# A change to a kernel

A Trainium2 kernel in Tile. Each change is traced through the code before it is run; then its result is given, and at the end why.

## The inputs

From the reference program:

~~~python
D_MODEL = 2048
BATCH = 1
SEQ = 256
DEPTH = 1
N_MEM = 256
NORM_EPS = 1e-6
SSD_WIDTH = D_MODEL // 2
SSD_HEAD_DIM = 64
SSD_HEADS = SSD_WIDTH // SSD_HEAD_DIM
SSD_GROUPS = 2
SSD_HEADS_PER_GROUP = SSD_HEADS // SSD_GROUPS
SSD_STATE = 128
SSD_CONV = 4
SSD_CHUNK = 128
SSD_CONV_DIM = SSD_WIDTH + 2 * SSD_GROUPS * SSD_STATE
SSD_IN = SSD_WIDTH + SSD_CONV_DIM + SSD_HEADS
RWKV_WIDTH = D_MODEL - SSD_WIDTH
RWKV_HEAD_DIM = 64
RWKV_HEADS = RWKV_WIDTH // RWKV_HEAD_DIM
RWKV_DECAY_RANK = 96
RWKV_AAA_RANK = 96
RWKV_GATE_RANK = 256
RWKV_IN = 3 * RWKV_WIDTH + RWKV_DECAY_RANK + RWKV_AAA_RANK + RWKV_GATE_RANK
RWKV_LN_EPS = 64e-5
MIX_WIDTH = SSD_WIDTH + RWKV_WIDTH
D_IN = SSD_IN + RWKV_IN
XATTN_HEADS = 4
XATTN_HEAD_DIM = D_MODEL // XATTN_HEADS
D_FF = 4 * D_MODEL
N_Q_HEADS = 16
N_KV_HEADS = 2
HEAD_DIM = 64
Q_PER_KV = N_Q_HEADS // N_KV_HEADS
WINDOW = 128
BLOCK = 128
ATTN_WIDTH = N_Q_HEADS * HEAD_DIM
KV_WIDTH = N_KV_HEADS * HEAD_DIM
SSM_GROUP = 16
def setup_inputs(seed=0):
    out = dict(first_inputs(seed))
    for name, value in second_inputs(seed + 1).items():
        if name != "x":
            out[name + "_2"] = value
    return out
def setup_inputs(seed=0):
    import zlib
    import numpy as np
    out = dict(_drawn_inputs(seed))
    spreads = {}
    factors = {'ssd_conv_b': 5.883,
     'ssd_norm_g': 4.377,
     'rwkv_w2': 6.392,
     'rwkv_a0': 3.647,
     'rwkv_k_k': 4.021,
     'rwkv_k_a': 2.707,
     'rwkv_ln_w': 7.649,
     'rwkv_ln_b': 8.0,
     'norm_x_g': 8.0,
     'norm_mem_g': 8.0,
     'norm_ffn_g': 2.973,
     'attn_norm_g_2': 6.805,
     'b_in_2': 4.392,
     'attn_sinks_2': 17.051,
     'ssm_a_re_2': 64.0,
     'ssm_a_im_2': 30.192,
     'ssm_log_dt_2': 37.48,
     'ssm_b_re_2': 41.376,
     'ssm_b_im_2': 46.216,
     'ssm_c_re_2': 42.456,
     'ssm_c_im_2': 42.584,
     'b_glu_2': 8.0,
     'ffn_norm_g_2': 3.642,
     'conv_b_2': 5.382,
     'final_norm_g_2': 7.755}
    for name, (base, spread) in spreads.items():
        noise = np.random.default_rng([zlib.crc32(name.encode()), seed]).standard_normal(out[name].shape)
        drawn = base * np.exp(spread * noise) if base else spread * noise
        out[name] = __import__('jax').numpy.asarray(drawn.astype(out[name].dtype))
    for name, factor in factors.items():
        out[name] = (out[name] * factor).astype(out[name].dtype)
    return out
~~~

## The kernel

This version passes the check below. Parts that the changes do not touch are left out, as marked.

~~~python
import math
from contextlib import ExitStack
import numpy as np
import concourse.bass as bass
import concourse.tile as tile
from concourse import mybir
from concourse._compat import with_exitstack
F32 = mybir.dt.float32
F32R = mybir.dt.float32r
I32 = mybir.dt.int32
AF = mybir.ActivationFunctionType
ALU = mybir.AluOpType
AX = mybir.AxisListType
P = 128
S = 256
# ... lines 16 to 94 left out
def _consts():
    i = np.arange(P)
    cc = {}
# ... lines 98 to 108 left out
    cc["nslope"] = np.tile(-slopes[None, :], (P, 1))
# ... lines 110 to 116 left out
def host(inputs):
# ... lines 118 to 169 left out
    vec.update(
# ... lines 171 to 177 left out
        ssm_d=_cols(sq["ssm_d_2"]), b_glu=_cols(np.concatenate(bgl)),
# ... lines 179 to 189 left out
    bl = np.zeros((2, P, 4, P), np.float32)
    cl = np.zeros((2, P, 16, 32), np.float32)
    for r, (bn, cn) in enumerate((("ssm_b_re_2", "ssm_c_re_2"), ("ssm_b_im_2", "ssm_c_im_2"))):
        bb, cc = sq[bn], sq[cn]
        for gg in range(32):
            i, e = gg // 2, gg % 2
            bl[r, 32 * (i % 4) + 16 * e:32 * (i % 4) + 16 * e + 16, i // 4, 64 * e:64 * e + 64] = bb[gg].T
            cl[r, 64 * e:64 * e + 64, i, 16 * e:16 * e + 16] = cc[gg].T
    out["s5b"] = np.ascontiguousarray(bl.transpose(1, 0, 2, 3)).reshape(P, -1)
# ... lines 199 to 243 left out
class Net:
    def __init__(self, ctx, tc, io):
# ... lines 246 to 261 left out
        for name, blocks in SEQ:
            allb = _blocks(WIDTHS[name], KDIM[name])[0]
            for b in blocks:
                width, us = allb[b]
                for c0, n, off in us:
                    self.units.append((name, b, width, c0, n, off))
        self.sides, self.nside, self.busy = [], 0, {}
        self.ncell = 0
        self.R, self.C, self.outs = Rows(self), Rows(self), 0
    def banks(self, n, phase):
        if phase != "a":
# ... lines 273 to 279 stand in the diff
        return self.mp.tile([P, S], F32, tag="g", name=name)
    def tm(self, name):
        return self.tp.tile([P, S], F32, tag="tm", name=name, bufs=NTM)
    def t(self, name, dt=F32, shape=(P, S)):
        return self.tp.tile(list(shape), dt, tag="t", name=name)
    def t2(self, name):
        return self.t2p.tile([P, 512], F32, tag="t2", name=name)
    def pair(self, pl, name, dt=F32):
        return pl.tile([P, 2, S], dt, tag="p", name=name)
    def small(self, name, n, kind="s"):
# ... lines 290 to 295 stand in the diff
        return self.tt(o, a, b, ALU.mult, e)
    def add(self, o, a, b, e=None):
        return self.tt(o, a, b, ALU.add, e)
    def sub(self, o, a, b, e=None):
        return self.tt(o, a, b, ALU.subtract, e)
    def stt(self, o, a, s, b, op0, op1):
        return self.nc.vector.scalar_tensor_tensor(o, a, s, b, op0=op0, op1=op1)
    def ts(self, o, a, s1, s2, op0, op1=ALU.bypass, e=None):
        return (e or self.nc.vector).tensor_scalar(o, a, s1, s2, op0=op0, op1=op1)
    def act(self, o, a, f, **k):
        return self.nc.scalar.activation(o, a, f, **k)
    def split(self, src, name, scale=None, pools=None):
# ... lines 308 to 310 left out
        else:
            out = self.pair(pools, name, F32R)
            hi, lo = out[:, 0], out[:, 1]
        if scale is None:
            self.act(hi, src, AF.Copy)
            self.sub(lo, src, hi.bitcast(F32))
        else:
# ... lines 318 to 323 stand in the diff
        mt, keep = self.meter, self.meter.t
        if force and self.sides:
            mt.clk["pe"] = max(mt.now(), min(e[0] for e in self.sides))
        for e in list(self.sides):
# ... lines 328 to 347 left out
            raw = self.rawp.tile([P, 1024], F32, tag="raw", name=f"raw_{dn}_{db}_{dc}")
# ... lines 349 to 357 left out
    def prep(self, between=None):
# ... lines 359 to 363 left out
        raw = self.raws.pop(self.nunit)[:, :m * width]
        wh = self.whp.tile([P, 1024], F32R, tag="wh", name=f"wh_{name}_{b}_{c0}")[:, :m * width]
        wl = self.wlp.tile([P, 1024], F32R, tag="wl", name=f"wl_{name}_{b}_{c0}")[:, :m * width]
        for a, e in self.pieces(self.nunit, m, width):
            self.nc.scalar.copy(wh[:, a:e], raw[:, a:e])
            self.sub(wl[:, a:e], raw[:, a:e], wh[:, a:e].bitcast(F32))
# ... lines 370 to 373 left out
        self.ready.append((name, b, c0, m, v(wh), v(wl), self.meter.t))
    def gemm(self, name, acts, evac, blocks=None, moving_w=False, hook=None):
# ... lines 376 to 379 left out
        for blk in (range(len(widths)) if blocks is None else blocks):
# ... lines 381 to 384 left out
            pss = [self.mmp.tile([P, 512], F32, tag="mm", name=f"mm_{name}_{blk}_{i}") for i in range(nt)]
            for c in range(0, nk, 1024 // width):
# ... lines 387 to 389 left out
                for n in range(nt):
                    s = slice(n * P, (n + 1) * P)
                    for k in range(m):
                        while acts[c + k] is None:
                            self.step(True)
                        pair = not isinstance(acts[c + k], tuple)
                        hi, lo = (acts[c + k][:, 0], acts[c + k][:, 1]) if pair else acts[c + k]
                        first, last = c + k == 0, c + k == nk - 1
# ... lines 398 to 400 left out
                        else:
                            o = pss[n][:, :S]
                            if pair and wide:
                                both = acts[c + k].rearrange("p a n -> p (a n)")
                                ops = ((pss[n], wh[:, k, s], both), (o, wl[:, k, s], hi))
                                if last:
# ... lines 407 to 409 left out
                        for q, (o, a, b) in enumerate(ops):
                            nc.tensor.matmul(o, a, b, start=first and q == 0, stop=last and q == len(ops) - 1)
                    mt.t = mt.now()
                    if c0 + m == nk:
                        if moving_w:
                            evac(blk, n, pss[n])
                        else:
                            o = pss[n][:, :S]
                            if wide:
                                f = self.tm(f"fold{name}{base + n}")
                                self.act(f, pss[n][:, S:], AF.Copy)
# ... lines 421 to 444 left out
    def col_sums(self, acc, name, pt=None):
        pt = self.pst(name) if pt is None else pt
# ... lines 447 to 451 left out
    def bcast(self, col, name, pt=None):
        pt = self.pst(name) if pt is None else pt
        for c in range(2):
            self.nc.tensor.matmul(pt[:, c * P:(c + 1) * P], col[:, c:c + 1].broadcast_to((P, P)), self.ident,
                                  start=True, stop=True)
        return pt[:, :S]
    def rms_col(self, acc, n, eps, name, pt=None, e=None):
        kind = "s" if pt is None else "n"
        pt = self.col_sums(acc, name + "ss") if pt is None else self.col_sums(acc, name, pt)
# ... lines 461 to 463 left out
    def norm_rows(self, acc, n, eps, name, wait=1):
        for _ in range(wait):
            yield
        pt = self.pst(name + "ss") if name == "in" else self.mmp.tile([P, 512], F32, tag="mm", name=name + "ss")
# ... lines 468 to 470 left out
        self.R[name] = self.row(self.C[name], "row_" + name, pt[:, S:])
        yield
    def row(self, col, name, pt=None):
        r = self.rowp.tile([P, S], F32, tag="row", name=name)
        self.act(r, self.bcast(col, name + "b", pt), AF.Copy)
        return r
    def v(self, name, i=0, n=1):
        o = VOFF[name] + i
        return self.vec[:, o:o + n]
    def c(self, name, a=0, b=None):
        o = COFF[name]
        return self.cst[:, o + a:o + (CONSTS[name].shape[1] if b is None else b)]
    def shift_mix(self, ut, mu, i, out, rows=P):
        self.act(out, ut[:rows, 4:260], AF.Copy, scale=self.half["1-" + mu][:rows, i:i + 1])
        self.stt(out, ut[:rows, 3:259], self.v(mu, i)[:rows], out, ALU.mult, ALU.add)
# ... lines 486 to 490 left out
    def rwkv_prep(self, i, ur, uk, uv, qd):
        nc = self.nc
        st = qd[i] = {}
# ... lines 494 to 504 left out
        pt = self.pst(f"wa{i}")
        for a, x in enumerate((self.th, self.pa)):
# ... lines 507 to 519 left out
        sc = self.scp.tile([P, 1], F32, tag="sc", name=f"sc{i}")
        self.sub(sc, cs[:, 0, 64:65], cs[:, 0, 128:129])
        self.sub(sc, sc, cs[:, 1, 64:65])
# ... lines 523 to 526 left out
        self.act(sc, sc, AF.Exp, scale=K0 / 2)
        kq = self.t(f"kq{i}")
        self.act(kq, k, AF.Square, scale=self.v("k_k", i))
        ka, be, al, rh = (self.g(f"{n}{i}") for n in ("ka", "be", "al", "rh"))
        w = lambda a: a.rearrange("p (c t) -> p c t", c=2)
        self.stt(w(al), w(k), self.v("k_k", i), e1[:, :, :P], ALU.mult, ALU.mult)
        self.stt(be, ic, 1.0, e2, ALU.add, ALU.mult)
        self.stt(be, k, self.v("k_k", i), be, ALU.mult, ALU.mult)
        k2 = self.t(f"k2{i}")
        self.ts(k2, ic, -1.0, self.half["k_a"][:, i:i + 1], ALU.add, ALU.mult)
        self.stt(k2, k2, 1.0, k, ALU.add, ALU.mult)
        yield
        pt = self.pst(f"ss{i}")
        for c in range(2):
            nc.tensor.matmul(pt[:, 2 * c:2 * c + 2], kq[:, c * P:(c + 1) * P], self.c("bone2"), start=True, stop=True)
        nn = self.nnp.tile([P, 4], F32, tag="nn", name=f"nn{i}")
        self.ts(nn, pt[:, 0:4], 1e-24, -2.0, ALU.max, ALU.mult)
        nc.vector.reciprocal(nn, nn)
        self.mul(ka, k2, e2)
        self.mul(w(rh), w(r), e1[:, :, 1:])
        q = self.t(f"q{i}")
        self.stt(q, r, self.v("r_k", i), k2, ALU.mult, ALU.mult)
        qh, ql = self.halves(self.t(f"qh{i}", F32R), self.t(f"ql{i}", F32R), q)
        yield
        pb = self.pst(f"pb{i}")
        nc.tensor.matmul(pb[:, :S], self.bones, qh, start=True, stop=False)
        nc.tensor.matmul(pb[:, :S], self.bones, ql, start=False, stop=True)
        bon = self.g(f"bon{i}")
        self.mul(bon, pb[:, :S], v)
        vt = self.g(f"vt{i}")
        for c in range(2):
            nc.tensor.transpose(pb[:, S + c * P:S + (c + 1) * P], v[:, c * P:(c + 1) * P], self.ident)
# ... lines 559 to 573 stand in the diff
        nc = self.nc
        gp = nc.gpsimd
        iv = lambda n: self.ivp.tile([P, 1024], F32, tag="iv", name=f"{n}{qn}")
        Dt = iv("D")
        gp.memset(Dt, 0.0)
        d3 = Dt.rearrange("p (c h) -> p c h", h=32)
        for i in (2 * qn, 2 * qn + 1):
            for h in range(2):
                for q in range(4):
                    s = slice(32 * q, 32 * q + 32)
                    o = (i % 2) * 4 + 2 * h
                    gp.tensor_copy(d3[s, :, o:o + 2].rearrange("p c h -> p h c"),
                                   qd[i]["ga"][h].rearrange("p (c t) -> p c t", c=2)[s, :, 32 * q:32 * q + 32])
# ... lines 587 to 591 left out
        T = self.ivp.tile([P, 256], F32, tag="ivt", name=f"T{qn}", bufs=1)
        nc.sync.dma_start(W, self.io["eye32"])
        w3 = W.rearrange("p (c i) -> p c i", i=32)
        for k in range(31, 0, -1):
            n = 32 - k
            t3 = T[:, :n * k].rearrange("p (c i) -> p c i", i=k)
            self.mul(t3, L[:, 32 * k:32 * k + k].unsqueeze(1).broadcast_to((P, n, k)),
                     w3[:, k:, k:k + 1].broadcast_to((P, n, k)), gp)
# ... lines 600 to 604 left out
        qd["wc"] = Wc.rearrange("p (c h) -> p c h", h=32)
    def rwkv_out(self, i, qd):
        nc = self.nc
        st = qd[i]
        ka, be, al, rh, vt, ga, nn, wc = (
            st["ka"], st["be"], st["al"], st["rh"], st["vt"], st["ga"], st["nn"], qd["wc"])
        hq = (i % 2) * 4
        yt = ka
        h64 = lambda h: slice(64 * h, 64 * h + 64)
        pt = self.pst(f"kt{i}")
        nc.tensor.transpose(pt[:, :P], ka[:, :P], self.ident)
        nc.tensor.transpose(pt[:, P:S], be[:, :P], self.ident)
        kbt = self.gp.tile([P, S], F32, tag="kb", name=f"kbt{i}", bufs=KB)
        self.act(kbt[:, :P], pt[:, :P], AF.Copy)
        self.mul(kbt[:, P:].rearrange("p (h j) -> p h j", h=2), pt[:, P:S].rearrange("p (h j) -> p h j", h=2),
                 nn[:, 0:2].unsqueeze(2).broadcast_to((P, 2, 64)))
        s0 = None
# ... lines 622 to 634 stand in the diff
            yield
            pt = self.pst(f"b{i}{c}")
            if c:
                nc.tensor.matmul(pt[:, :P], al[:, cc], s0, start=True, stop=False)
            for h in range(2):
                nc.tensor.matmul(pt[:, h64(h)], gks[h][:, P:2 * P], vt[:, c * P + 64 * h:c * P + 64 * h + 64],
                                 start=c == 0, stop=c == 0 or h == 1)
            b, z = be[:, cc], al[:, cc]
            self.act(b, pt[:, :P], AF.Copy)
            yield
            for q in range(4):
                rows = slice(32 * q, 32 * q + 32)
                if q:
                    pt = self.pst(f"c{i}{c}{q}")
                    for h in range(2):
                        nc.tensor.matmul(pt[rows, h64(h)], ga[h][:32 * q, c * P + 32 * q:c * P + 32 * q + 32],
                                         z[:32 * q, h64(h)], start=True, stop=True)
                    self.add(b[rows], b[rows], pt[rows, :P])
                    yield
                pt = self.pst(f"z{i}{c}{q}")
                for h in range(2):
                    nc.tensor.matmul(pt[rows, h64(h)], wc[rows, :, hq + 2 * h + c], b[rows, h64(h)], start=True, stop=True)
                nc.vector.tensor_copy(z[rows], pt[rows, :P])
# ... lines 658 to 670 stand in the diff
            for h in range(2):
                o = pt[:, h64(h)]
                nc.tensor.matmul(o, gks[h][:, :P], vt[:, c * P + 64 * h:c * P + 64 * h + 64], start=c == 0, stop=False)
                nc.tensor.matmul(o, gks[h][:, S:3 * P], z[:, h64(h)], start=False, stop=c == 0 or h == 1)
            self.act(yt[:, cc], pt[:, :P], AF.Copy)
            yield
        lo = kbt
# ... lines 678 to 692 left out
        pt = self.pst(f"yT{i}")
        for c in range(2):
            nc.tensor.transpose(pt[:, c * P:(c + 1) * P], yt[:, c * P:(c + 1) * P], self.ident)
        for a in range(2):
            self.hilo(pt[:, S:], [w[:, a * P:(a + 1) * P] for w in lws], self.pg[a], a == 0, a == 1)
        y3, bon = self.t(f"y3{i}"), st["bon"]
# ... lines 699 to 705 left out
    def ssd_conv(self, j, ps, rB):
# ... lines 707 to 710 left out
        for tap in (2, 1, 0):
            self.stt(y, ut[:, 1 + tap:257 + tap], w(tap), y, ALU.mult, ALU.add)
# ... lines 713 to 715 left out
    def silu2(self, o, y):
        self.act(o, y, AF.Tanh)
        self.stt(o, o, 1.0, y, ALU.add, ALU.mult)
    def ssd(self, u0):
        nc = self.nc
        s1 = self.ssdp
        sm = lambda n, k=32: s1.tile([P, k], F32, tag=n, name="ssd_" + n)
        pt = self.pst("dtT")
        for c in range(2):
            nc.tensor.transpose(pt[:, c * P:(c + 1) * P], u0[:, 4 + c * P:4 + (c + 1) * P], self.ident)
        x, e, s, s2, p, dt, da = (sm(n) for n in ("x", "e", "s", "s2", "p", "dt", "da"))
        c2 = lambda a: a.rearrange("p (c h) -> p c h", c=2)
        self.add(c2(x), pt.rearrange("p (c f) -> p c f", c=4)[:, 0:2, 96:112], self.v("dt_bias", 0, 16).unsqueeze(1).broadcast_to((P, 2, 16)))
# ... lines 729 to 735 left out
        for k in range(7, 0, -1):
            self.stt(p, p, 1.0 / (2 * k + 1), s2, ALU.add, ALU.mult)
        self.stt(p, p, 1.0, s, ALU.add, ALU.mult)
        self.ts(x, x, 0.0, None, ALU.max)
        self.stt(dt, p, 2.0, x, ALU.mult, ALU.add)
        a = sm("a", 16)
        self.act(a, self.v("a_log", 0, 16), AF.Exp)
        self.stt(c2(da), c2(dt), -1.0, a.unsqueeze(1).broadcast_to((P, 2, 16)), ALU.mult, ALU.mult)
        yield
        tri = self.c("mk", 0, P)
        pt = self.pst("cs")
        nc.tensor.matmul(pt[:, 0:32], tri, da, start=True, stop=True)
        nc.tensor.matmul(pt[:, 32:48], self.onesf, da[:, 0:16], start=True, stop=True)
        pcs, dte = sm("pcs"), sm("dte", 16)
        self.act(pcs, pt[:, 0:32], AF.Copy)
        self.sub(dte, pt[:, 32:48], pcs[:, 0:16])
        self.act(dte, dte, AF.Exp)
        yield
# ... lines 754 to 763 stand in the diff
        pt = self.pst("cb")
        for g in range(2):
            for c in range(2):
                s = slice(c * P, (c + 1) * P)
                nc.tensor.matmul(pt[:, (2 * g + c) * P:(2 * g + c + 1) * P], bT[g][:, s], cT[g][:, s], start=True, stop=True)
        cb = s1.tile([P, 4, P], F32, tag="cb", name="cbm")
        self.mul(cb, pt.rearrange("p (a b) -> p a b", a=4), tri.unsqueeze(1).broadcast_to((P, 4, P)))
        yield
        pt = self.pst("bt")
        for g in range(2):
            nc.tensor.transpose(pt[:, g * P:(g + 1) * P], bT[g][:, :P], self.ident)
        bt = self.g("btok")
        self.act(bt, pt[:, :S], AF.Copy)
# ... lines 777 to 779 left out
        for j in range(8):
# ... lines 781 to 784 left out
            pt = self.pst(f"xt{j}")
            for c in range(2):
                nc.tensor.transpose(pt[:, c * P:(c + 1) * P], xs[:, c * P:(c + 1) * P], self.ident)
            xd = self.g(f"xd{j}")
            v4 = lambda a: a.rearrange("p (c h f) -> p c h f", c=2, h=2)
            self.mul(v4(xd), v4(pt[:, :S]), dt3[:, :, 2 * j:2 * j + 2].unsqueeze(3).broadcast_to((P, 2, 2, 64)))
            xe = self.t(f"xe{j}")[:, :P]
            self.mul(xe.rearrange("p (h f) -> p h f", h=2), xd[:, :P].rearrange("p (h f) -> p h f", h=2),
# ... lines 793 to 799 stand in the diff
            for h in range(2):
                for c in range(2):
                    hh = 16 * c + 2 * j + h
                    self.act(m[:, 2 * h + c], pb[:, (2 * h + c) * P:(2 * h + c + 1) * P], AF.Relu, scale=-1.0, bias=pcs[:, hh:hh + 1])
            ce = self.t(f"ce{j}").rearrange("p (a b) -> p a b", a=2)
            self.act(ce, pb.rearrange("p (h c l) -> p h c l", h=2, c=2)[:, :, 1], AF.Exp)
            self.act(m, m, AF.Exp, scale=-1.0)
            yield
            self.mul(m.rearrange("p (h c) l -> p h (c l)", h=2), m.rearrange("p (h c) l -> p h (c l)", h=2),
                     cb[:, 2 * g:2 * g + 2].rearrange("p c l -> p (c l)").unsqueeze(1).broadcast_to((P, 2, S)))
            self.mul(ce, ce, cT[g][:, P:].unsqueeze(1).broadcast_to((P, 2, P)))
            ps = self.pst(f"st{j}")
            nc.tensor.matmul(ps[:, :P], bt[:, g * P:(g + 1) * P], xe, start=True, stop=True)
            st = self.t(f"sst{j}")[:, :P]
# ... lines 814 to 824 stand in the diff
            yield
        self.xbc = None
        for g in range(2):
            acc = self.g(f"sacc{g}")
# ... lines 829 to 843 left out
            self.act(rg, self.bcast(col, f"sgb{g}"), AF.Copy)
            for j in range(4 * g, 4 * g + 4):
                self.stt(ys[j], ys[j], self.v("ssd_norm_g", j), rg, ALU.mult, ALU.mult)
# ... lines 847 to 849 left out
    def sq_acc(self, acc, src, first, scale=None, e=None):
        kw = {} if scale is None else {"scale": scale}
        sq = acc if first else self.tm("sq")
        self.act(sq, src, AF.Square, **kw)
        if not first:
            self.add(acc, acc, sq, e)
    def hilo(self, o, a, b, first=True, last=True):
        (ah, al), (bh, bl) = a, b
        for q, (x, y) in enumerate(((ah, bh), (ah, bl), (al, bh))):
            self.nc.tensor.matmul(o, x, y, start=first and q == 0, stop=last and q == 2)
    def halves(self, hi, lo, src):
        self.act(hi, src, AF.Copy)
        self.sub(lo, src, hi.bitcast(F32))
        return hi, lo
    def xattn(self, h):
        nc = self.nc
        scale = 512 ** -0.5
        ks = [self.split(self.kT[4 * h + j], f"ks{h}{j}", pools=self.ap) for j in range(4)]
        yield
        pt = self.pst(f"sc{h}")
        for st in range(2):
            for j in range(4):
                q = [a[:, st * P:(st + 1) * P] for a in self.qT[4 * h + j]]
                self.hilo(pt[:, st * S:(st + 1) * S], q, (ks[j][:, 0], ks[j][:, 1]), j == 0, j == 3)
# ... lines 874 to 876 left out
        p = self.t2(f"p{h}").rearrange("p (a m) -> p a m", a=2)
        for st in range(2):
            self.act(p[:, st], pt[:, st * S:(st + 1) * S], AF.Exp, scale=scale, bias=nb[:, st:st + 1], accum_out=sm[:, st:st + 1])
        nc.vector.reciprocal(rc, sm)
        for st in range(2):
            self.ts(p[:, st], p[:, st], rc[:, st:st + 1], None, ALU.mult)
        yield
        pt = self.pst(f"pT{h}")
        for st in range(2):
            for mt in range(2):
                nc.tensor.transpose(pt[:, mt * S + st * P:mt * S + (st + 1) * P], p[:, st, mt * P:(mt + 1) * P], self.ident)
        ph, pl = self.halves(*(self.t2p.tile([P, 2, S], F32R, tag="t2", name=f"pT{h}{e}") for e in "hl"),
                             pt.rearrange("p (a m) -> p a m", a=2))
        vs = [[self.halves(*(self.tp.tile([P, S], F32R, tag="tm", name=f"vs{h}{mt}{a}{e}", bufs=NTM) for e in "hl"), self.vtok[h][mt][a])
               for a in range(2)] for mt in range(2)]
        yield
        for j in range(0, 4, 2):
            pt = self.pst(f"o{h}{j}")
# ... lines 895 to 901 left out
    def swa(self, i):
        nc = self.nc
        q, kT = self.q2[i], self.k2T
        h64 = lambda h: slice(64 * h, 64 * h + 64)
# ... lines 906 to 917 stand in the diff
        m2 = mx.rearrange("p (b h) -> p b h", b=2)
        skb = sk.unsqueeze(1).broadcast_to((P, 2, 2))
        self.tt(m2, m2, skb, ALU.max)
        self.ts(mx, mx, -1.0, None, ALU.mult)
        self.add(es.rearrange("p (b h) -> p b h", b=2), m2, skb)
        yield
        for b in range(2):
            w = P * (b + 1)
            for h in range(2):
                j = 2 * b + h
                self.act(sc[b][:, h, :w], sc[b][:, h, :w], AF.Exp, bias=mx[:, j:j + 1], accum_out=sm[:, j:j + 1])
# ... lines 929 to 931 left out
        for b in range(2):
            w = P * (b + 1)
            for h in range(2):
                j = 2 * b + h
                self.ts(sc[b][:, h, :w], sc[b][:, h, :w], sm[:, j:j + 1], None, ALU.mult)
        yield
        p0 = self.pst(f"wp0{i}")
        p1 = self.pst(f"wp1{i}")
        for h in range(2):
            nc.tensor.transpose(p0[:, h * P:(h + 1) * P], sc[0][:, h, :P], self.ident)
            for sb in range(2):
                nc.tensor.transpose(p1[:, (2 * sb + h) * P:(2 * sb + h + 1) * P], sc[1][:, h, sb * P:(sb + 1) * P], self.ident)
        t0 = self.t(f"wt0{i}")
        t1 = self.t2(f"wt1{i}").rearrange("p (a m) -> p a m", a=4)
        self.act(t0, p0[:, :S], AF.Copy)
# ... lines 947 to 957 stand in the diff
        if self.ncell % 16 == 0:
            self.cells = self.g(f"cells{self.ncell // 16}")
        o = 16 * (self.ncell % 16)
        self.ncell += 1
        c = self.cells[:, o:o + 16]
        return c if dt == F32 else c.bitcast(dt)
    def exp_exact(self, x):
        T = self.cell
# ... lines 966 to 969 left out
        self.stt(f, k, -0.693359375, xc, ALU.mult, ALU.add)
        self.stt(f, k, 2.12194440054690583e-4, f, ALU.mult, ALU.add)
        self.ts(p, f, 1.0 / 5040, None, ALU.mult)
        for c in (1.0 / 720, 1.0 / 120, 1.0 / 24, 1.0 / 6, 0.5, 1.0):
            self.stt(p, p, c, f, ALU.add, ALU.mult)
# ... lines 975 to 978 left out
        self.sub(k, k, h)
# ... lines 980 to 985 left out
    def s5_setup(self):
        nc = self.nc
        T = self.cell
        are, aim, ldt = self.v("a_re", 0, 16), self.v("a_im", 0, 16), self.v("log_dt", 0, 16)
# ... lines 990 to 999 left out
        self.stt(r, k, -1.5703125, th, ALU.mult, ALU.add)
        self.stt(r, k, -4.837512969970703125e-4, r, ALU.mult, ALU.add)
        self.stt(r, k, -7.549790126404332e-08, r, ALU.mult, ALU.add)
        self.mul(r2, r, r)
        self.ts(sp, r2, 2.7557319e-6, None, ALU.mult)
        for c in (-1.98412698e-4, 8.33333333e-3, -1.66666667e-1):
            self.stt(sp, sp, c, r2, ALU.add, ALU.mult)
        self.stt(sp, sp, 1.0, r, ALU.add, ALU.mult)
        self.ts(cp, r2, -2.7557319e-7, None, ALU.mult)
        for c in (2.48015873e-5, -1.38888889e-3, 4.16666667e-2, -0.5):
            self.stt(cp, cp, c, r2, ALU.add, ALU.mult)
# ... lines 1011 to 1013 left out
        m1, sg, sc, t = T("m1"), T("sg"), T("sc"), T("t")
# ... lines 1015 to 1023 left out
        nc.vector.tensor_copy(sc, kb)
        self.ts(sc, sc, -1.0, 1.0, ALU.mult, ALU.add)
        m0, sn, cn = T("m0"), T("sn"), T("cn")
        self.ts(m0, m1, -1.0, 1.0, ALU.mult, ALU.add)
        for o, a, b, s in ((sn, sp, cp, sg), (cn, cp, sp, sc)):
# ... lines 1029 to 1036 left out
        self.mul(ni, mag, sn)
# ... lines 1038 to 1047 left out
        self.sub(zi, zi, t)
        self.mul(zi, zi, den)
        self.s5mag = self.s5p.tile([P, 16], F32, tag="mag", name="mag")
        nc.vector.tensor_copy(self.s5mag, mag)
        yield
        b16 = lambda a: a.unsqueeze(2).broadcast_to((P, 16, 32))
        w = lambda a: a.rearrange("p (i m) -> p i m", i=16)
        self.czr = self.s5p.tile([P, 16, 32], F32, tag="czr", name="czr")
        self.czi = self.s5p.tile([P, 16, 32], F32, tag="czi", name="czi")
        cr, ci, t2 = self.t2("s5cr"), self.t2("s5ci"), w(self.t2("s5ct"))
        for a, x in enumerate((cr, ci)):
            nc.sync.dma_start(x, self.io["s5c"][:, a * 512:(a + 1) * 512])
        cr, ci = w(cr), w(ci)
        self.mul(self.czr, cr, b16(zr))
        self.mul(t2, ci, b16(zi))
        self.sub(self.czr, self.czr, t2)
        self.mul(self.czi, cr, b16(zi))
        self.mul(t2, ci, b16(zr))
        self.stt(self.czi.rearrange("p i m -> p (i m)"), self.czi.rearrange("p i m -> p (i m)"), -1.0, t2.rearrange("p i m -> p (i m)"),
# ... lines 1067 to 1069 left out
        C, Sn = cn, sn
        for b in range(2):
            c = self.s5p.tile([P, 16, 16], F32, tag=f"ct{b}", name=f"ct{b}")
            s = self.s5p.tile([P, 16, 16], F32, tag=f"st{b}", name=f"st{b}")
# ... lines 1074 to 1076 left out
            while n < 16:
                bc = lambda a: a.unsqueeze(2).broadcast_to((P, 16, n))
                tmp = self.t(f"rt{b}{n}").rearrange("p (i m) -> p i m", i=16)
                o = slice(n, 2 * n)
                self.mul(c[:, :, o], c[:, :, :n], bc(C))
                self.mul(tmp[:, :, :n], s[:, :, :n], bc(Sn))
                self.sub(c[:, :, o], c[:, :, o], tmp[:, :, :n])
# ... lines 1084 to 1089 left out
                self.sub(C2, C2, t)
                self.stt(S2, C, 2.0, Sn, ALU.mult, ALU.mult)
                C, Sn = C2, S2
                n *= 2
            self.tab.append((c, s))
            yield
    def s5_table(self, i):
        gp = self.nc.gpsimd
        (cl, sl), (ch, sh) = self.tab
        lo = lambda a: a[:, i].unsqueeze(1).broadcast_to((P, 16, 16))
        hi = lambda a: a[:, i].unsqueeze(2).broadcast_to((P, 16, 16))
        w = lambda a: a.rearrange("p (a b) -> p a b", a=16)
        tmp = lambda n: self.tm(f"{n}{i}")
        c, s, t = self.g(f"tc{i}"), self.g(f"tsn{i}"), tmp("tt")
        self.mul(w(c), hi(ch), lo(cl), gp)
        self.mul(w(t), hi(sh), lo(sl), gp)
        self.sub(c, c, t, gp)
        t = tmp("tu")
        self.mul(w(s), hi(sh), lo(cl), gp)
        self.mul(w(t), hi(ch), lo(sl), gp)
        self.add(s, s, t, gp)
        return c, s
# ... lines 1112 to 1154 stand in the diff
@with_exitstack
def tile_net(ctx, tc, io, out):
    m = Net(ctx, tc, io)
    nc = m.nc
    pool = lambda name, bufs: ctx.enter_context(tc.tile_pool(name=name, bufs=bufs))
    m.rowp = pool("row", 2)
    m.t2p = pool("t2", T2)
    m.vec = m.cp.tile([P, NVEC], F32, tag="vec", name="vec")
    m.cst = m.cp.tile([P, NCONST], F32, tag="cst", name="cst")
    m.ident = m.c("ident")
# ... lines 1165 to 1174 left out
    m.scp = mpool("sc", 6)
    m.nnp = mpool("nn", 8)
# ... lines 1177 to 1198 left out
    m.act(warm, m.ones, AF.Copy)
    first = lambda: (xs.load(0), nc.sync.dma_start(gmix, io["vec"][:, VOFF["norm_mix_g"]:VOFF["norm_mix_g"] + 16]))
    m.fetch(1, [lambda: xs.load(1), first])
# ... lines 1202 to 1224 left out
    def hook_in(cnt):
        nonlocal ms
        if cnt == 2:
            nc.sync.dma_start(m.cst, io["cst"])
            m.bones = m.cp.tile([P, P], F32R, tag="bones", name="bonesr")
            m.act(m.bones, m.c("bones"), AF.Copy)
# ... lines 1231 to 1249 left out
    def quarter(q, qd):
        while len([1 for i in (2 * q, 2 * q + 1) if "bon" in qd.get(i, {})]) < 2:
# ... lines 1252 to 1254 left out
        yield from m.limited("inv", 1, m.rwkv_inv(q, qd))
        for i in (2 * q, 2 * q + 1):
            m.side(m.limited("out", OL, m.rwkv_out(i, qd)))
    def evac_in(n, ps):
# ... lines 1259 to 1279 left out
        elif kind in "krv":
            us[kind, i] = m.utile(ps, rB, f"u{kind}{i}")
            if kind == "v":
                qd = quarters.setdefault(i // 2, {})
# ... lines 1284 to 1297 left out
    m.kT = [None] * 16
    def evac_k(n, ps):
        m.kT[n] = m.m(f"kT{n}")
# ... lines 1301 to 1326 left out
    def hook_oa(cnt):
        for n in range(2 * cnt, min(2 * cnt + 2, 16)):
            xin[n] = (m.m if n < XM else m.g)(f"xin{n}")
            ins = nc.sync.dma_start(xin[n], io["x"][:, n * S:(n + 1) * S])
# ... lines 1331 to 1341 left out
        nxt[n] = m.split(x[:, n], f"{name}{n}", scale=gvec, pools={"xu": m.ap, "xa": (None, m.mp if n < 8 else None)}.get(name, m.mp))
        for acc, sc in accs:
# ... lines 1344 to 1376 left out
        rr = m.rowp.tile([P, S], F32, tag="row", name="row2sq")
# ... lines 1378 to 1382 left out
    m.s5p = s5ctx.enter_context(tc.tile_pool(name="s5p", bufs=1))
    m.s5b = [m.s5p.tile([P, 2, 4, P], F32R, tag=f"s5b{e}", name=f"s5b{e}") for e in "hl"]
    for a in range(2):
        raw = m.t2(f"s5braw{a}")
        nc.sync.dma_start(raw, io["s5b"][:, a * 512:(a + 1) * 512])
        bh, bl = (b[:, a].rearrange("p i m -> p (i m)") for b in m.s5b)
# ... lines 1389 to 1435 left out
    m.u2, m.q2, m.at2, m.gl = [None] * 4, [None] * 8, [None] * 8, [None] * 4
# ... lines 1437 to 1487 left out
    mg = [None] * 16
# ... lines 1489 to 1491 left out
        mg[n] = m.split(sg[n], f"mg{n}", scale=0.5, pools=m.mp)
# ... lines 1493 to 1495 left out
    m.u2 = m.q2 = m.at2 = m.gl = None
# ... lines 1497 to 1507 left out
    mg = None
# ... lines 1509 to 1548 left out
def kernel(**inputs):
# ... lines 1550 to 1553 left out
    for name, a in host(inputs).items():
        arrays[f"in_{name}_dram"] = a
        io[name] = nc.dram_tensor(f"in_{name}_dram", a.shape, mybir.dt.from_np(a.dtype), kind="ExternalInput").ap()
# ... lines 1557 to 1562 left out
~~~

## The check

Each version is built for the chip and then run in the instruction-level simulator with its race detector on. The run must end, and the outputs must be finite and agree with the reference within bounds. A version can fail by a data race, a semaphore race, a deadlock, NaN or inf, wrong values, a read of memory that it has not written, or a refusal by the build. The simulator fills memory that was never written with NaN and refuses most reads of bytes that still belong to an earlier tile. Tile gives a tile its slot at its first write; tiles of one tag take their slots in the order in which the code first writes them, while other ready work may be reordered; a deadlock over slots is found when the kernel is built. The race detector takes semaphore waits and drains, with what follows from them, as order. Queue order serves between TensorE's matmuls and transposes, except in the row-tile case below; on another engine it does not order a compute instruction's write after an earlier compute instruction's read, whatever the distance. It also counts as data races, when nothing orders them, two engines on one PSUM bank and 32-partition quadrant, reads included; two matmuls from different row tiles of one tiling mode into one bank and quadrant; and two Pool instructions in which different Q7 cores both read or both write the same 16 partitions, the cores being counted from each operand's start partition. A wait on an engine's compute instruction covers its earlier compute instructions. Most reads of SBUF or PSUM bytes last written under another tensor's name are refused, padding included.

## Change 1, to the kernel above

~~~diff
--- before.py
+++ after.py
@@ -273,7 +273,10 @@
             self.bankctx.close()
         self.bankctx = self.ctx.enter_context(ExitStack())
         pool = lambda name, bufs: self.bankctx.enter_context(self.tc.tile_pool(name=name + phase, bufs=bufs, space=bass.MemoryType.PSUM))
-        self.ps, self.mmp = pool("ps", 8 - n), pool("mm", n)
+        if n < 7:
+            self.ps, self.ps2, self.mmp = pool("ps", 6 - n), pool("pd", 1), pool("mm", n)
+        else:
+            self.ps, self.mmp = pool("ps", 8 - n), pool("mm", n)
     def g(self, name, dt=F32, shape=(P, S)):
         return self.gp.tile(list(shape), dt, tag="g", name=name)
     def m(self, name):
@@ -290,6 +293,9 @@
         return self.sp.tile([P, n], F32, tag=f"{kind}{n}", name=name)
     def pst(self, name):
         return self.ps.tile([P, 512], F32, tag="ps", name=name)
+    def pst2(self, name):
+        t = self.ps2.tile([P, 2, 512], F32, tag="pd", name=name)
+        return [t[:, 0], t[:, 1]]
     def tt(self, o, a, b, op, e=None):
         return (e or self.nc.vector).tensor_tensor(o, a, b, op=op)
     def mul(self, o, a, b, e=None):
@@ -318,6 +324,11 @@
             self.act(hi, src, AF.Copy, scale=scale)
             self.stt(lo, src, scale, hi.bitcast(F32), ALU.mult, ALU.subtract)
         return out
+    def beside(self, mms):
+        for n, (o, a, b, first, last) in enumerate(mms):
+            ins = self.nc.tensor.matmul(o, a, b, start=first, stop=last)
+            if n:
+                self.tc.keep_in_program_order(ins)
     def side(self, gen, hop=0.0):
         self.sides.append([self.meter.t, gen, hop])
     def step(self, force=False):
@@ -559,15 +570,13 @@
         self.act(vt, pb[:, S:], AF.Copy)
         yield
         ga = [self.g(f"ga{i}{h}") for h in range(2)]
+        pts = self.pst2(f"gb{i}")
+        rows = [slice(64 * h, 64 * h + 64) for h in range(2)]
+        ch = [slice(c * P, (c + 1) * P) for c in range(2)]
+        self.beside([(pts[h][:, cc], be[rows[h], cc], al[rows[h], cc], True, True) for cc in ch for h in range(2)])
         for h in range(2):
-            pt = self.pst(f"gb{i}{h}")
-            rows = slice(64 * h, 64 * h + 64)
-            for c in range(2):
-                cc = slice(c * P, (c + 1) * P)
-                nc.tensor.matmul(pt[:, cc], be[rows, cc], al[rows, cc], start=True, stop=True)
-            for c in range(2):
-                cc = slice(c * P, (c + 1) * P)
-                self.stt(ga[h][:, cc], pt[:, cc], nn[:, 2 * c + h:2 * c + h + 1], self.c("mk", P), ALU.mult, ALU.mult)
+            for c, cc in enumerate(ch):
+                self.stt(ga[h][:, cc], pts[h][:, cc], nn[:, 2 * c + h:2 * c + h + 1], self.c("mk", P), ALU.mult, ALU.mult)
         st.update(ka=ka, be=be, al=al, rh=rh, vt=vt, ga=ga, bon=bon, sc=sc, nn=nn)
         yield
     def rwkv_inv(self, qn, qd):
@@ -622,13 +631,12 @@
         for c in range(2):
             cc = slice(c * P, (c + 1) * P)
             gks = []
+            pts = self.pst2(f"gkp{i}{c}")
+            self.beside([(pts[h][:, n * P:(n + 1) * P], a[h64(h), cc], b[h64(h), cc], True, True)
+                         for n, (a, b) in enumerate(((ka, rh), (ka, al), (be, rh))) for h in range(2)])
             for h in range(2):
                 gk = self.t2(f"gk{i}{c}{h}")
-                pt = self.pst(f"gkp{i}{c}{h}")
-                r = h64(h)
-                nc.tensor.matmul(pt[:, 0:P], ka[r, cc], rh[r, cc], start=True, stop=True)
-                nc.tensor.matmul(pt[:, P:2 * P], ka[r, cc], al[r, cc], start=True, stop=True)
-                nc.tensor.matmul(pt[:, 2 * P:3 * P], be[r, cc], rh[r, cc], start=True, stop=True)
+                pt = pts[h]
                 self.mul(gk[:, :S], pt[:, :S], self.c("mk"))
                 self.stt(gk[:, S:3 * P], pt[:, S:3 * P], nn[:, 2 * c + h:2 * c + h + 1], self.c("mk", 0, P), ALU.mult, ALU.mult)
                 gks.append(gk)
@@ -658,13 +666,12 @@
                 yield
             if c == 0:
                 pt = self.pst(f"s{i}")
-                for h in range(2):
-                    nc.tensor.matmul(pt[h64(h), :64], kbt[:, h64(h)], vt[:, h64(h)], start=True, stop=False)
-                    nc.tensor.matmul(pt[h64(h), :64], kbt[:, P + 64 * h:P + 64 * h + 64], z[:, h64(h)], start=False, stop=True)
+                nc.tensor.matmul(pt[:, :P], kbt[:, P:], z, start=True, stop=False)
+                nc.tensor.matmul(pt[:, :P], kbt[:, :P], vt[:, :P], start=False, stop=True)
                 s0 = self.t(f"s0{i}")[:, :P]
                 nc.gpsimd.memset(s0, 0.0)
                 for h in range(2):
-                    self.ts(s0[h64(h), h64(h)], pt[h64(h), :64], st["sc"][h64(h)], None, ALU.mult)
+                    self.ts(s0[h64(h), h64(h)], pt[h64(h), h64(h)], st["sc"][h64(h)], None, ALU.mult)
             pt = self.pst(f"y{i}{c}")
             if c:
                 nc.tensor.matmul(pt[:, :P], rh[:, cc], s0, start=True, stop=False)
@@ -754,10 +761,12 @@
         pt = self.pst("csT")
         for c in range(2):
             nc.tensor.transpose(pt[:16, c * P:(c + 1) * P], pcs[:, 16 * c:16 * c + 16], self.ident)
-        csh, csl, one = (s1.tile([16, k], F32R, tag=n, name="ssd_" + n) for n, k in (("csh", S), ("csl", S), ("one", 16)))
-        self.act(csh, pt[:16, :S], AF.Copy)
-        self.sub(csl, pt[:16, :S], csh.bitcast(F32))
-        self.act(one, self.ident[:16, :16], AF.Copy)
+        csh, csl, one = (s1.tile([P, k], F32R, tag=n, name="ssd_" + n) for n, k in (("csh", S), ("csl", S), ("one", 16)))
+        nc.gpsimd.memset(csh.bitcast(F32), 0.0)
+        nc.gpsimd.memset(csl.bitcast(F32), 0.0)
+        self.act(csh[:16], pt[:16, :S], AF.Copy)
+        self.sub(csl[:16], pt[:16, :S], csh[:16].bitcast(F32))
+        self.act(one, self.ident[:, :16], AF.Copy)
         while len(self.xbc) < 4:
             yield
         bT, cT = self.xbc[0:2], self.xbc[2:4]
@@ -793,7 +802,7 @@
                      dte3[:, 2 * j:2 * j + 2].unsqueeze(2).broadcast_to((P, 2, 64)))
             pb = self.pst(f"bc{j}")
             for h in range(2):
-                row = one[:, 2 * j + h:2 * j + h + 1].broadcast_to((16, P))
+                row = one[:, 2 * j + h:2 * j + h + 1].broadcast_to((P, P))
                 nc.tensor.matmul(pb[:, h * S:(h + 1) * S], row, csh, start=True, stop=False)
                 nc.tensor.matmul(pb[:, h * S:(h + 1) * S], row, csl, start=False, stop=True)
             m = self.t2(f"m{j}").rearrange("p (a b) -> p a b", a=4)
@@ -814,11 +823,10 @@
             self.act(st, ps[:, :P], AF.Copy)
             yield
             py = self.pst(f"ys{j}")
-            for h in range(2):
-                f = slice(64 * h, 64 * h + 64)
-                nc.tensor.matmul(py[f, :P], xd[:, 64 * h:64 * h + 64], m[:, 2 * h], start=True, stop=True)
-                nc.tensor.matmul(py[f, P:S], xd[:, P + 64 * h:P + 64 * h + 64], m[:, 2 * h + 1], start=True, stop=False)
-                nc.tensor.matmul(py[f, P:S], st[:, f], ce[:, h], start=False, stop=True)
+            fs = [slice(64 * h, 64 * h + 64) for h in range(2)]
+            self.beside([(py[f, P:S], st[:, f], ce[:, h], True, False) for h, f in enumerate(fs)]
+                        + [(py[f, P:S], xd[:, P + 64 * h:P + 64 * h + 64], m[:, 2 * h + 1], False, True) for h, f in enumerate(fs)]
+                        + [(py[f, :P], xd[:, f], m[:, 2 * h], True, True) for h, f in enumerate(fs)])
             y = xs
             self.stt(y, xs, self.v("ssd_d", j), py[:, :S], ALU.mult, ALU.add)
             ys.append(y)
@@ -906,12 +914,13 @@
         mx, sm, es = (self.small(f"w{n}{i}", 4) for n in ("mx", "sm", "es"))
         sk = self.v("sinks", 0, 16).rearrange("p (h i) -> p h i", h=2)[:, :, i]
         sc = [self.t2(f"wsc{i}{b}").rearrange("p (a m) -> p a m", a=2) for b in range(2)]
+        pts = self.pst2(f"ws{i}")
+        self.beside([(pts[h][:, P * b:P * b + P * (b + 1)], q[h64(h), b * P:(b + 1) * P], kT[h64(h), :P * (b + 1)], True, True)
+                     for b in range(2) for h in range(2)])
         for h in range(2):
-            pt = self.pst(f"ws{i}{h}")
             for b in range(2):
                 w = P * (b + 1)
-                o = pt[:, P * b:P * b + w]
-                nc.tensor.matmul(o, q[h64(h), b * P:(b + 1) * P], kT[h64(h), :w], start=True, stop=True)
+                o = pts[h][:, P * b:P * b + w]
                 self.stt(sc[b][:, h, :w], self.c("dist", S - w, S), self.c("nslope", i + 8 * h, i + 8 * h + 1), o, ALU.mult, ALU.add)
         for b in range(2):
             nc.vector.tensor_reduce(mx[:, 2 * b:2 * b + 2], sc[b][:, :, :P * (b + 1)], axis=AX.X, op=ALU.max)
@@ -947,11 +956,9 @@
         self.act(t1, p1.rearrange("p (a m) -> p a m", a=4), AF.Copy)
         yield
         pt = self.pst(f"wo{i}")
-        for h in range(2):
-            f = h64(h)
-            nc.tensor.matmul(pt[f, :P], self.v2[:, f], t0[:, h * P:(h + 1) * P], start=True, stop=True)
-            nc.tensor.matmul(pt[f, P:S], self.v2[:, f], t1[:, h], start=True, stop=False)
-            nc.tensor.matmul(pt[f, P:S], self.v2[:, P + 64 * h:P + 64 * h + 64], t1[:, 2 + h], start=False, stop=True)
+        self.beside([(pt[h64(h), P:S], self.v2[:, h64(h)], t1[:, h], True, False) for h in range(2)]
+                    + [(pt[h64(h), P:S], self.v2[:, P + 64 * h:P + 64 * h + 64], t1[:, 2 + h], False, True) for h in range(2)]
+                    + [(pt[h64(h), :P], self.v2[:, h64(h)], t0[:, h * P:(h + 1) * P], True, True) for h in range(2)])
         self.at2[i] = self.split(pt[:, :S], f"at{i}")
         yield
     def cell(self, name, dt=F32):
@@ -1112,43 +1119,51 @@
     def s5(self):
         nc = self.nc
         nxt = self.s5_table(0)
+        b2 = lambda a: a.broadcast_to((P, 2, S))
+        pair = lambda a: a.rearrange("p (a t) -> p a t", a=2)
         for qd in range(4):
             uh, ul = self.split(self.u2[qd], f"u2s{qd}")
             bh, bl = self.s5b
-            py = self.pst(f"py{qd}")
-            for e in range(4):
-                i = 4 * qd + e
-                rows = slice(32 * e, 32 * e + 32)
-                pt = self.pst(f"bu{i}")
-                for a in range(2):
-                    for q, (b, u) in enumerate(((bl, uh), (bh, ul), (bh, uh))):
-                        nc.tensor.matmul(pt[:, a * S:(a + 1) * S], b[rows, a, qd], u[rows], start=q == 0, stop=q == 2)
-                w = pt.rearrange("p (a t) -> p a t", a=2)
-                ct, sn = (a.unsqueeze(1) for a in nxt)
-                nxt = self.s5_table(i + 1) if i < 15 else None
-                b2 = lambda a: a.broadcast_to((P, 2, S))
-                t1 = self.t2(f"r1_{i}").rearrange("p (a t) -> p a t", a=2)
-                t2 = self.t2(f"r2_{i}").rearrange("p (a t) -> p a t", a=2)
-                self.mul(t1, w, b2(ct))
-                self.mul(t2, w, b2(sn))
-                self.add(t1[:, 0], t1[:, 0], t2[:, 1])
-                self.sub(t1[:, 1], t1[:, 1], t2[:, 0])
-                xi = self.t2(f"xi_{i}").rearrange("p (a t) -> p a t", a=2)
-                mg = self.s5mag[:, i:i + 1].broadcast_to((P, S))
-                for a in range(2):
-                    nc.vector.tensor_tensor_scan(xi[:, a], mg, t1[:, a], 0.0, op0=ALU.mult, op1=ALU.add)
+            y = self.t(f"s5y{qd}")
+            for e0 in (0, 2):
+                rot = []
+                pts = self.pst2(f"bu{4 * qd + e0}")
+                rows = [slice(32 * e, 32 * e + 32) for e in (e0, e0 + 1)]
+                self.beside([(pts[d][:, a * S:(a + 1) * S], b[rows[d], a, qd], u[rows[d]], n == 0, n == 2)
+                             for a in range(2) for n, (b, u) in enumerate(((bl, uh), (bh, ul), (bh, uh))) for d in range(2)])
+                i0 = 4 * qd + e0
+                tabs, turned = [], []
+                for d in range(2):
+                    w = pair(pts[d])
+                    ct, sn = (a.unsqueeze(1) for a in nxt)
+                    nxt = self.s5_table(i0 + d + 1) if i0 + d < 15 else None
+                    t1, t2 = pair(self.t2(f"r1_{i0 + d}")), pair(self.t2(f"r2_{i0 + d}"))
+                    self.mul(t1, w, b2(ct))
+                    self.mul(t2, w, b2(sn))
+                    tabs.append((ct, sn))
+                    turned.append((t1, t2))
                 yield
-                t1 = self.t2(f"q1_{i}").rearrange("p (a t) -> p a t", a=2)
-                t2 = self.t2(f"q2_{i}").rearrange("p (a t) -> p a t", a=2)
-                self.mul(t1, xi, b2(ct))
-                self.mul(t2, xi, b2(sn))
-                self.sub(t1[:, 0], t1[:, 0], t2[:, 1])
-                self.add(t1[:, 1], t1[:, 1], t2[:, 0])
-                nc.tensor.matmul(py[rows, :S], self.czr[:, i], t1[:, 0], start=True, stop=False)
-                nc.tensor.matmul(py[rows, :S], self.czi[:, i], t1[:, 1], start=False, stop=True)
+                for d in range(2):
+                    i = i0 + d
+                    (ct, sn), (t1, t2) = tabs[d], turned[d]
+                    self.add(t1[:, 0], t1[:, 0], t2[:, 1])
+                    self.sub(t1[:, 1], t1[:, 1], t2[:, 0])
+                    xi = pair(self.t2(f"xi_{i}"))
+                    mg = self.s5mag[:, i:i + 1].broadcast_to((P, S))
+                    for a in range(2):
+                        nc.vector.tensor_tensor_scan(xi[:, a], mg, t1[:, a], 0.0, op0=ALU.mult, op1=ALU.add)
+                    self.mul(t1, xi, b2(ct))
+                    self.mul(t2, xi, b2(sn))
+                    self.sub(t1[:, 0], t1[:, 0], t2[:, 1])
+                    self.add(t1[:, 1], t1[:, 1], t2[:, 0])
+                    rot.append(t1)
+                    yield
+                py = self.pst(f"py{qd}{e0}")
+                self.beside([(py[32 * e:32 * e + 32, :S], cz[:, 4 * qd + e], rot[e - e0][:, a], a == 1, a == 0)
+                             for a, cz in ((1, self.czi), (0, self.czr)) for e in (e0 + 1, e0)])
+                r = slice(32 * e0, 32 * e0 + 64)
+                self.stt(y[r], self.u2[qd][r], self.v("ssm_d", qd)[r], py[r, :S], ALU.mult, ALU.add)
                 yield
-            y = self.t(f"s5y{qd}")
-            self.stt(y, self.u2[qd], self.v("ssm_d", qd), py[:, :S], ALU.mult, ALU.add)
             self.act(y, y, AF.Gelu)
             self.gl[qd] = self.split(y, f"gl{qd}")
             yield
~~~

### Trace

1. The hunks in order:
- `banks`: for n < 7, `ps` gets 6-n banks, a new pool `pd` gets one two-bank slot, and `mm` gets n.
- `pst2`: hands out the two banks of one [P,2,512] tile.
- `beside`: issues matmuls with kept order.
- `rwkv_prep`: the gb products of both heads go into one pd tile.
- `rwkv_out`: the gkp products go into pd. The state product becomes one 128x128 pair.
- `ssd`: csh, csl and one grow from 16 to 128 partitions, with memsets. `row` broadcasts to (P,P). The ys matmuls are reordered.
- `swa`: the scores go into pd and the wo matmuls are reordered.
- `s5`: channels are taken in pairs. Tables, r1 and r2 live longer, q1 and q2 vanish, and py is split per pair with y written in halves.

2. Banks. (6-n)+2+n = 8, so PSUM is exactly full. With n = 4, ps has 2, pd has 2 and mm has 4. The calls that give n are left out. Which places hold two `ps` tiles at once? `swa` writes `p0` and `p1` together, so it can use two. Most other printed users take one tile and read it before the next yield. Whether n is at most 4 in that phase cannot be seen.

3. gb. The list for c=0 is (bank 0, rows 0:64), (bank 1, rows 64:128), and c=1 repeats it. The row tiles are 0 and 64. Do two row tiles meet in one bank and quadrant? `pts[h]` ties row tile h to bank h for every c, so they do not. Each matmul has start and stop both true. The second start in a bank clears bits but not data, and the c=0 group is already complete. Readers take columns 0:256 of each bank, and all of those were written. A DVE read of bank 0 comes after both of its writers in program order, and same-bank accesses of one tensor by two engines are serialised. DVE on bank 0 beside PE on bank 1 is no collision.

4. Reuse of the single pd slot. In s5, e0=0 uses row tiles 0 and 32, and e0=2 uses 64 and 96 in the same two banks. Could row tile 64 write bank 0 while row tile 0 is still writing? The new tile waits for release of the old one, meaning after the DVE `self.mul(t1, w, b2(ct))` and `self.mul(t2, w, b2(sn))`. Those waited for the writers of the bank. The order is therefore a semaphore chain, not queue order. The same chain covers alternation with `ws{i}`. Every pst2 user reads its tile before its next yield, so no generator keeps pd while another asks for it.

5. gkp. The six matmuls are n=0,1,2 with h=0,1 inside. Columns 0:384 of bank h are written and read as :256 and 256:384. The pairs (ka,rh), (ka,al), (be,rh) match the removed lines.

6. State product. The old code wrote block h as kbt[:,h]^T vt[:,h] + kbt[:,P+64h]^T z[:,h]. The new product is the full one, whose diagonal block h is the same sum. `pt[h64(h), h64(h)]` reads exactly the diagonal. The off-diagonal blocks are finite and ignored, and s0 keeps its zeros from the memset. z rows are complete after q=3. One bank holds one group: start, then stop.

7. csh and csl. Rows 16:128 are zeroed by the Pool memset over the whole tile and rows 0:16 are then overwritten by ACT and DVE. Tile orders the pairs of writes. Both memsets start at partition 0, so each Q7 core keeps its own 16 partitions. The operand is SBUF, which is legal for Pool. `one` is `ident[:, :16]`: rows 16 and up are zero, so K=128 adds 0*0. With no memset those rows would be NaN, but they are written. One doubt remains. The zeros are written through `bitcast(F32)` and read as F32R, while other F32R operands are written by an ACT or DVE output of that type. Zero is exact in either form. Whether the builder insists on a typed producer is not stated by the Trainium skill, so this stays an open risk.

8. ys. Per quadrant pair h, the order is P:S start (st, ce), P:S accumulate (xd c=1), then :P start. Does the late start damage the earlier sum? By the PSUM page of the Trainium skill, first_mm clears bits over bank times quadrants and not data, and the P:S group has finished by then. Head h=1 starts on partitions 64:128, in other quadrants, so it does not clear h=0's open group. K is 128 throughout, so no row tiles arise. `xd[:, f]` equals the old `xd[:, 64*h:64*h+64]`. The wo list has the same shape: v2 first half with t1[:,h], second half with t1[:,2+h], then t0.

9. swa scores. b=0 writes 0:128 and b=1 writes 128:384 in bank h, from row tile 64h. The read `o` uses the same slices.

10. s5 indices. At i0=0, d=0 takes table 0 and makes table 1, then d=1 takes table 1 and makes table 2. In the middle, i0=6 starts with table 6. At i0=14, d=0 makes table 15, and d=1 has i0+d=15 and gives None. All are right. In bank d the sequence is a=0, n=0..2, then a=1, n=0..2, with d alternating inside. Each bank's group closes before its next start.

11. s5 in-place work. t1 is consumed by the scans and then overwritten by `self.mul(t1, xi, b2(ct))`. xi is complete, and the DVE write after a read gets Tile's wait. rot[d] holds both rotated halves. The py list is a=1 with czi as start, then a=0 with czr as stop, for e0+1 and e0 each in its own quadrant. The sum equals the old one in another order. `rot[e - e0][:, a]` pairs czr with part 0 and czi with part 1, as before.

12. y. Rows 0:64 are written at e0=0 and 64:128 at e0=2, so all 128 exist before Gelu. The stt operands u2, v and py all start at the same partition.

13. Slots. Just before xi_0, live t2 tiles are r1 and r2 for two channels, so xi makes five, where the old code peaked lower. swa may add wsc0 and wsc1 across its yields. Tables take six `g` tiles instead of four. Could xi_0 wait for a slot whose owner waits on xi_0? Yes if T2 is small, but the values of T2 and of the g pool are left out. No cycle follows from the printed lines.

14. Weighing. No printed line gives a wrong index, a race or an unwritten read. The riskiest new access is the reuse of pd's banks by other row tiles, closed by the release after the DVE reads of `w`. The remaining risks are the F32 memset under an F32R operand (a build refusal), and slot deadlock over t2 or over `ps` with 6-n banks. The forecast is that the version passes.

Verdict before the run: it passes the check (chance of passing: 66 in 100).

### Result

The version passed the check. It also gave the right result on a Trainium2 chip.

## Why change 1 passed

A near version deadlocked:

~~~text
DeadlockException: Deadlock detected!
Tile ws0_19841 (needed by I-19842, InstMatmult from kernel.py::223) is waiting for a slot of tag 'pd' of pool 'pdb' (bufs=1); all of that tag's slots are held by bu0_19804.
Tile tt6_21104 (needed by I-21106, InstTensorTensor from kernel.py::223) is waiting for a slot of tag 'tm' of pool 'tmp' (bufs=8); all of that tag's slots are held by tt2_20129, tt3_20370, tt4_20609, tt5_20860, tu2_20133, tu3_20374, tu4_20613, tu5_20864.
[cut]
~~~

From that version to this one:

~~~diff
--- before.py
+++ after.py
@@ -1132,12 +1132,19 @@
                 self.beside([(pts[d][:, a * S:(a + 1) * S], b[rows[d], a, qd], u[rows[d]], n == 0, n == 2)
                              for a in range(2) for n, (b, u) in enumerate(((bl, uh), (bh, ul), (bh, uh))) for d in range(2)])
+                i0 = 4 * qd + e0
+                tabs, turned = [], []
                 for d in range(2):
-                    i = 4 * qd + e0 + d
                     w = pair(pts[d])
                     ct, sn = (a.unsqueeze(1) for a in nxt)
-                    nxt = self.s5_table(i + 1) if i < 15 else None
-                    t1, t2 = pair(self.t2(f"r1_{i}")), pair(self.t2(f"r2_{i}"))
+                    nxt = self.s5_table(i0 + d + 1) if i0 + d < 15 else None
+                    t1, t2 = pair(self.t2(f"r1_{i0 + d}")), pair(self.t2(f"r2_{i0 + d}"))
                     self.mul(t1, w, b2(ct))
                     self.mul(t2, w, b2(sn))
+                    tabs.append((ct, sn))
+                    turned.append((t1, t2))
+                yield
+                for d in range(2):
+                    i = i0 + d
+                    (ct, sn), (t1, t2) = tabs[d], turned[d]
                     self.add(t1[:, 0], t1[:, 0], t2[:, 1])
                     self.sub(t1[:, 1], t1[:, 1], t2[:, 0])
@@ -1146,6 +1153,4 @@
                     for a in range(2):
                         nc.vector.tensor_tensor_scan(xi[:, a], mg, t1[:, a], 0.0, op0=ALU.mult, op1=ALU.add)
-                    yield
-                    t1, t2 = pair(self.t2(f"q1_{i}")), pair(self.t2(f"q2_{i}"))
                     self.mul(t1, xi, b2(ct))
                     self.mul(t2, xi, b2(sn))
~~~

The easiest place to break is the one `pd` slot (`pool("pd", 1)`), which `s5` and `swa` share. This version reads both banks of a `bu` tile, `self.mul(t1, w, b2(ct))` and `self.mul(t2, w, b2(sn))` for d=0 and d=1, before the first `yield`. Its release therefore needs nothing written after another generator's code. The tables and r1/r2 pairs are carried over the yield in `tabs` and `turned` instead.

The near version yielded after the scans of d=0 and again after that channel's rotation, with bank 1 still unread. The message names the result: `ws0_19841` waits for the `pd` slot held by `bu0_19804`. The slot could be freed only by the d=1 multiplies, written after the yields. The return edge is not named. Likely it is tag `t2`: `wsc` tiles of `swa` come before `r1_1` in code order, their first writes need the `ws0` matmuls, and `r1_1` must be written to free `bu0`. The `tm` line (`tt6_21104`, eight slots held) is likely a follow-on among the tables.

The deciding rule, one tag's tiles taking slots in code order with a deadlock found at build, is the checker's; the holder comes from the message. Other `pst2` users also read their tile before yielding.

The trace in hindsight. The forecast was right. Step 4 decided it: every `pst2` user reads its tile before its next yield, so no generator keeps `pd` while another asks for it. The near version broke exactly that condition. Step 13's counts, five `t2` tiles and six table tiles, agree with the code, but its closing rested on left-out values (`T2`, the `g` pool). Step 2 rested on the unseen calls that give n. The pass settles both doubts for this build, and step 7's doubt about a memset through `bitcast(F32)` under an F32R operand: the builder accepts it. The chip run gave the right result as well.

To carry over. When generators interleaved by yields come to share a one-slot tag, check that each one issues every read of its tile before its next yield, the second bank of a two-bank tile included.
